# A change to a kernel

A Trainium2 kernel in Tile. Each change is traced through the code before it is run; then its result is given, and at the end why.

## The inputs

From the reference program:

~~~python
D_MODEL = 1024
BATCH = 1
SEQ = 512
DEPTH = 2
GRID_W = 64
CTX_LEN = 256
N_HEADS = 8
HEAD_DIM = 64
V_DIM = 2 * HEAD_DIM
QK_W = N_HEADS * 2 * HEAD_DIM
ATTN_W = N_HEADS * V_DIM
Q_BLOCK = 128
ROPE_BASE = 10000.0
ROPE_AXIS_DIM = HEAD_DIM // 2
SSM_W = D_MODEL // 2
SSM_GROUP = 16
SSM_GROUPS = SSM_W // SSM_GROUP
SSM_STATE = 64
N_GROUPS = 4
EXPERTS_PER_GROUP = 8
N_EXPERTS = N_GROUPS * EXPERTS_PER_GROUP
TOP_K = 2
EXPERT_HIDDEN = D_MODEL // 2
MOE_BLOCK = 128
KVU_W = QK_W + ATTN_W + SSM_W
IN_W = KVU_W + QK_W + 2 * D_MODEL
ALPHA = (2.0 * DEPTH) ** 0.25
BETA = (8.0 * DEPTH) ** -0.25
LN_EPS = 1e-5
MOD_INIT = 0.5
kernel_name = 'hybrid_diffattn_s5_hmoe_prefix_trunk'
~~~

The reference program's inputs, by name, type and shape:

~~~text
x: float32 [1, 512, 1024]
c: float32 [1, 1024]
ctx: float32 [1, 256, 1024]
c_ctx: float32 [1024]
w_mod: float32 [2, 1024, 6144]
b_mod: float32 [2, 6144]
w_in: float32 [2, 1024, 5632]
lam_q1: float32 [2, 64]
lam_k1: float32 [2, 64]
lam_q2: float32 [2, 64]
lam_k2: float32 [2, 64]
subln_g: float32 [2, 128]
ssm_a_re: float32 [2, 2, 32, 64]
ssm_a_im: float32 [2, 2, 32, 64]
ssm_log_dt: float32 [2, 2, 32]
ssm_b_re: float32 [2, 2, 32, 64, 16]
ssm_b_im: float32 [2, 2, 32, 64, 16]
ssm_c_re: float32 [2, 2, 32, 16, 64]
ssm_c_im: float32 [2, 2, 32, 16, 64]
ssm_d: float32 [2, 512]
w_glu: float32 [2, 512, 512]
b_glu: float32 [2, 512]
w_pa: float32 [2, 1024, 1024]
w_ps: float32 [2, 512, 1024]
w_o: float32 [2, 1024, 1024]
ln1_g: float32 [2, 1024]
ln1_b: float32 [2, 1024]
router_g_w: float32 [2, 1024, 4]
router_g_b: float32 [2, 4]
router_e_w: float32 [2, 1024, 32]
router_e_b: float32 [2, 32]
moe_w1: float32 [2, 32, 1024, 512]
moe_w3: float32 [2, 32, 1024, 512]
moe_w2: float32 [2, 32, 512, 1024]
ln2_g: float32 [2, 1024]
ln2_b: float32 [2, 1024]
~~~

## The kernel

This version passes the check below. Parts that the changes do not touch are left out, as marked.

~~~python
import math
from contextlib import ExitStack
from itertools import chain
import numpy as np
import concourse.bass as bass
from concourse import mybir
F32 = mybir.dt.float32
F32R = mybir.dt.float32r
I32 = mybir.dt.int32
AF = mybir.ActivationFunctionType
ALU = mybir.AluOpType
AX = mybir.AxisListType
PSUM = bass.MemoryType.PSUM
DRAM = bass.MemoryType.DRAM
P = 128
D = 1024
LAT = 512
CTX = 256
TOK = LAT + CTX
DEPTH = 2
NH = 8
G = 32
NST = 64
GC = 16
STEP = 8
NBLK = TOK // STEP
NCTXB = CTX // STEP
NE = 32
FF = 512
LN_EPS = 1e-5
SMALL = 64
BIG = 128
MAXBIG = (23, 15)
NCH = tuple(NE + b for b in MAXBIG)
ALPHA = (2.0 * DEPTH) ** 0.25
GELU_C = math.sqrt(2.0 / math.pi)
TWO_PI_1 = 6.28125
TWO_PI_2 = 0.0019350051879882812
TWO_PI_3 = 2.0 * math.pi - 6.28125 - 0.0019350051879882812
ROUND = 12582912.0
CHAN = list(range(2, 10)) + [10 + 3 * j + i for j in range(4) for i in range(2)]
def _layout(inp):
    a = {}
    c = np.ascontiguousarray
    a["x"] = c(inp["x"].reshape(LAT, D))
    a["ctx"] = c(inp["ctx"].reshape(CTX, D))
    a["c"] = c(np.stack([inp["c"].reshape(D), inp["c_ctx"]]))
    a["w_mod"] = c(inp["w_mod"].reshape(DEPTH, P, 8, 24, 256).transpose(0, 3, 1, 2, 4).reshape(DEPTH, 24, P, 2048))
    a["b_mod"] = c(inp["b_mod"])
    a["b_modc"] = c(inp["b_mod"].reshape(DEPTH, 48, P).transpose(0, 2, 1))
    w = inp["w_in"]
    wk, wv, wu, wq, wga, wgs = np.split(w, [1024, 2048, 2560, 3584, 4608], axis=2)
    def pairs(t):
        return t.reshape(DEPTH, D, 4, 4, 2, 2, 16).transpose(0, 1, 2, 5, 3, 4, 6).reshape(DEPTH, D, 4, 256)
    cols = [wu.reshape(DEPTH, D, 2, 256), wga.reshape(DEPTH, D, 4, 256), wgs.reshape(DEPTH, D, 4, 256)]
    kq = [pairs(wk), pairs(wq), wv.reshape(DEPTH, D, 4, 256)]
    cols.append(np.stack(kq, axis=3).reshape(DEPTH, D, 12, 256))
    w = np.concatenate(cols, axis=2)
    w = w.reshape(DEPTH, 8, P, 22, 256).transpose(0, 3, 2, 1, 4)
    a["w_in"] = c(w.reshape(DEPTH, 22, P, 2048))
    w = w[:, CHAN].reshape(DEPTH, len(CHAN), P, 8, 2, P).transpose(0, 1, 4, 2, 3, 5)
    a["w_in"][:, CHAN] = w.reshape(DEPTH, len(CHAN), 2, P, 1024).transpose(0, 1, 3, 2, 4).reshape(DEPTH, len(CHAN), P, 2048)
    a["lam"] = c(np.stack([inp["lam_q1"], inp["lam_k1"], inp["lam_q2"], inp["lam_k2"]], axis=1))
    a["subln"] = c(inp["subln_g"].reshape(DEPTH, P, 1))
    for n in ("a_re", "a_im"):
        a["s_" + n] = c(inp["ssm_" + n].transpose(0, 1, 3, 2).reshape(DEPTH, P, G))
    a["s_dt"] = c(inp["ssm_log_dt"])
    for n in ("b_re", "b_im"):
        a["s_" + n] = c(inp["ssm_" + n].transpose(0, 1, 3, 2, 4).reshape(DEPTH, P, G * GC))
    for n in ("c_re", "c_im"):
        a["s_" + n] = c(inp["ssm_" + n].transpose(0, 1, 4, 2, 3).reshape(DEPTH, P, G * GC))
    a["s_d"] = c(inp["ssm_d"].reshape(DEPTH, 8, 4, GC).transpose(0, 2, 3, 1))
    for n, kk in (("w_glu", 4), ("w_ps", 4), ("w_pa", 8)):
        nn = inp[n].shape[2] // P
        t = inp[n].reshape(DEPTH, kk, P, nn, P).transpose(0, 3, 2, 1, 4)
        if kk == 4:
            t = t.reshape(DEPTH, nn // 2, 2, P, 4, P).transpose(0, 1, 3, 2, 4, 5)
        a[n] = c(t.reshape(DEPTH, -1, P, 8 * P))
    a["w_o"] = c(inp["w_o"].reshape(DEPTH, 8, P, 4, 256).transpose(0, 3, 2, 1, 4).reshape(DEPTH, 4, P, 2048))
    a["b_glu"] = c(inp["b_glu"].reshape(DEPTH, 4, P).transpose(0, 2, 1))
    for n in ("ln1_g", "ln1_b", "ln2_g", "ln2_b"):
        a[n] = c(inp[n])
    rw = np.concatenate([inp["router_g_w"], inp["router_e_w"]], axis=2)
    a["rw"] = c(rw.reshape(DEPTH, 8, P, 36).transpose(0, 2, 1, 3).reshape(DEPTH, P, 8 * 36))
    a["rb"] = c(np.concatenate([inp["router_g_b"], inp["router_e_b"]], axis=1))
    for n in ("moe_w1", "moe_w3", "moe_w2"):
        a[n] = c(inp[n])
# ... lines 88 to 104 left out
    row = np.repeat(np.arange(rows, dtype=f32), 64)
    col = np.tile(np.arange(64, dtype=f32), rows)
    inv = f32(1.0) / (f32(10000.0) ** (np.arange(0, 32, 2, dtype=f32) / f32(32)))
    ang = np.concatenate([row[:, None] * inv, col[:, None] * inv], axis=-1).T
# ... lines 109 to 111 left out
def bc(ap, shape):
    return ap.to_broadcast(shape)
class Tags:
    def __init__(self, pool, bufs):
        self.p, self.bufs = pool, bufs
    def tile(self, shape, dtype, name, tag, bufs=None):
        return self.p.tile(shape, dtype, name=name, tag=tag, bufs=bufs or self.bufs[tag])
class Trunk:
    def __init__(self, ctx, tc, a):
# ... lines 121 to 123 left out
        self.cp = ctx.enter_context(tc.tile_pool(name="cp", reuse_waits="tile", bufs=1))
        self.dp = ctx.enter_context(tc.tile_pool(name="dp", reuse_waits="tile", bufs=1, space=DRAM))
# ... lines 126 to 130 left out
        self.ident, self.tri, self.sel2, self.eye16 = k[:, 0:128], k[:, 128:256], k[:, 256:258], k[:, 272:288]
# ... lines 132 to 137 left out
        self.d_mod = dp.tile([DEPTH, 2, 6 * D], F32, name="d_mod")
# ... lines 139 to 144 left out
        self.d_h = [dp.tile([n, D], F32, name=f"d_h{l}") for l, n in enumerate((TOK, LAT))]
        self.d_f = [dp.tile([2 * n, D], F32, name=f"d_f{l}") for l, n in enumerate((TOK, LAT))]
        self.nsplit = 0
    def pool(self, es, name, bufs=1, **kw):
        if "space" not in kw:
            kw["reuse_waits"] = "tile"
        return es.enter_context(self.tc.tile_pool(name=name, bufs=bufs, **kw))
    def fill(self, n=1):
        while n and self.fillers:
            try:
                next(self.fillers[0])
                n -= 1
            except StopIteration:
                self.fillers.pop(0)
    def split(self, hi, lo, src, eng=None):
        nc = self.nc
        nc.scalar.activation(hi, src, AF.Copy)
        (eng or nc.gpsimd).tensor_tensor(lo, src, hi.bitcast(F32), op=ALU.subtract)
    def exp(self, pool, x):
        v = self.nc.vector
        shp = [x.shape[0], x.shape[1]]
        n, r = (pool.tile(shp, F32, name=t, tag=t) for t in ("exp_n", "exp_r"))
        ni = pool.tile(shp, I32, name="exp_i", tag="exp_i")
        v.tensor_scalar(x, x, 88.0, -110.0, ALU.min, ALU.max)
        v.tensor_scalar(n, x, 1.0 / math.log(2.0), ROUND, ALU.mult, ALU.add)
        v.tensor_scalar(n, n, ROUND, -127.0, ALU.subtract, ALU.max)
        v.scalar_tensor_tensor(r, n, -0.693359375, x, ALU.mult, ALU.add)
        v.scalar_tensor_tensor(r, n, 2.12194440054690583e-4, r, ALU.mult, ALU.add)
        v.tensor_scalar(n, n, 127.0, 8388608.0, ALU.add, ALU.mult)
        v.tensor_copy(ni, n)
        v.tensor_scalar(x, r, 1.0 / 5040, None, ALU.mult)
        for k in (720, 120, 24, 6, 2, 1):
            v.scalar_tensor_tensor(x, x, 1.0 / k, r, ALU.add, ALU.mult)
        v.scalar_tensor_tensor(x, x, 1.0, ni.bitcast(F32), ALU.add, ALU.mult)
    def mod_init(self, l0_only=False):
        nc, cp, a = self.nc, self.cp, self.a
        cr = cp.tile([P, 2, 8], F32, name="cr")
        nc.sync.dma_start(cr, a["c"].rearrange("v (p k) -> p v k", k=8))
        th = cp.tile([P, 2, 8], F32, name="cth")
        nc.scalar.activation(th, cr, AF.Tanh, scale=0.5)
        nc.vector.tensor_scalar(th, th, 0.5, 0.5, ALU.mult, ALU.add)
        self.cv = cp.tile([P, 8, 32], F32, name="cv")
        nc.vector.memset(self.cv, 0.0)
        nc.vector.tensor_tensor(self.cv[:, :, 0:2].rearrange("p k v -> p v k"), cr, th, op=ALU.mult)
        self.modc, self.bmc = [], []
        for l in range(DEPTH):
            self.modc.append(cp.tile([P, 16, 2], F32, name=f"modc{l}"))
            b = cp.tile([P, 16], F32, name=f"bmc{l}")
            nc.sync.dma_start(b, a["b_modc"][l][:, 0:16])
            nc.vector.tensor_scalar(b[:, 8:16], b[:, 8:16], 1.0, None, ALU.add)
            self.bmc.append(b)
    def mod_chunk(self, l, n):
        nc, a = self.nc, self.a
        raws = []
        for h in range(2):
            raw = self.wr.tile([P, 4, 256], F32, name="raw", tag="raw")
            nc.sync.dma_start(raw, a["w_mod"][l, n][:, h * 1024:(h + 1) * 1024].rearrange("p (k c) -> p k c", c=256))
            raws.append(raw)
        ps = self.pp.tile([P, 512], F32, name="mps", tag=self.mtags[0])
        for k in range(8):
            j = k % 4
            nc.tensor.matmul(ps[32 * j:32 * j + 32, 0:256], self.cv[:, k, :], raws[k // 4][:, k % 4], start=k < 4, stop=k >= 4)
        part = self.mp.tile([P, 256], F32, name="mpart", tag="mpart")
        nc.vector.tensor_copy(part, ps[:, 0:256])
# ... lines 209 to 237 stand in the diff
        if n < 8:
            for h in range(2):
                nc.tensor.matmul(pc[:, 2 * h:2 * h + 2], part[:, h * 128:(h + 1) * 128], self.sel2, start=True, stop=True)
            nc.vector.tensor_tensor(self.modc[l][:, 2 * n:2 * n + 2], pc[:, 0:4].rearrange("p (h v) -> p h v", v=2),
                                    bc(self.bmc[l][:, 2 * n:2 * n + 2, None], [P, 2, 2]), op=ALU.add)
        else:
            bt = self.mp.tile([2, 256], F32, name="mbt", tag="mbt")
            nc.sync.dma_start(bt, a["b_mod"][l:l + 1, n * 256:(n + 1) * 256].to_broadcast([2, 256]))
            nc.tensor.matmul(pc[0:2, 0:256], self.sel2, part, start=True, stop=True)
            row = self.mp.tile([2, 256], F32, name="mrow", tag="mrow")
            nc.vector.scalar_tensor_tensor(row, pc[0:2, 0:256], 1.0 if 16 <= n < 20 else 0.0, bt, ALU.add, ALU.add)
            nc.sync.dma_start(self.d_mod[l][:, n * 256:(n + 1) * 256], row)
    def mod_chunks(self, l, lo, hi):
        for n in range(lo, hi):
            self.mod_chunk(l, n)
            yield
    def make_hx(self, l):
        nc, a, pp = self.nc, self.a, self.pp
        self.hh = self.hp.tile([P, 8, TOK], F32R, name="hh")
        self.hl = self.hp.tile([P, 8, TOK], F32R, name="hl")
        xs = []
        for t in range(6):
            x = self.xp.tile([P, D], F32, name=f"x{t}", tag=f"x{t}")
            if l == 0:
                src = a["ctx"][t * P:(t + 1) * P] if t < 2 else a["x"][(t - 2) * P:(t - 1) * P]
            else:
                src = self.d_x[1][t * P:(t + 1) * P]
            nc.sync.dma_start(x, src)
            xs.append(x)
        for k in range(8):
            h = self.xp.tile([P, TOK], F32, name="h32", tag="h32", bufs=2)
            pc = pp.tile([P, 512], F32, name="tc", tag="pj")
            for t in range(2):
                nc.tensor.transpose(pc[:, t * P:(t + 1) * P], xs[t][:, k * P:(k + 1) * P], self.ident)
            pl = pp.tile([P, 512], F32, name="tl", tag="pj")
            for t in range(4):
                nc.tensor.transpose(pl[:, t * P:(t + 1) * P], xs[2 + t][:, k * P:(k + 1) * P], self.ident)
            m = self.modc[l]
            nc.vector.tensor_scalar(h[:, 0:CTX], pc[:, 0:CTX], m[:, 8 + k, 1:2], m[:, k, 1:2], ALU.mult, ALU.add)
            nc.vector.tensor_scalar(h[:, CTX:TOK], pl, m[:, 8 + k, 0:1], m[:, k, 0:1], ALU.mult, ALU.add)
            self.split(self.hh[:, k], self.hl[:, k], h, nc.vector if k % 2 else nc.gpsimd)
    def w_chunk(self, src, pool=None, tag="w{}"):
        nc = self.nc
        hi, lo = [], []
        n = 256
        for h in range(src.shape[1] // 1024):
            raw = self.wr.tile([P, 4, 256], F32, name="raw", tag="raw")
            nc.sync.dma_start(raw.rearrange("p k c -> p (k c)"), src[:, h * 1024:(h + 1) * 1024])
            wh = (pool or self.wp).tile([P, 4, 256], F32R, name="wh", tag=tag.format("h", h))
            wl = (pool or self.wp).tile([P, 4, 256], F32R, name="wl", tag=tag.format("l", h))
            self.split(wh, wl, raw)
            hi += [wh[:, k] for k in range(4)]
            lo += [wl[:, k] for k in range(4)]
        return hi, lo
# ... lines 292 to 294 left out
        nc.tensor.matmul(ps, ah, bh, start=first, stop=False)
        nc.tensor.matmul(ps, ah, bl, start=False, stop=False)
        nc.tensor.matmul(ps, al, bh, start=False, stop=last)
    def proj_t(self, ps, w, lo, hi):
        for k in range(8):
            self.mm3(ps, (w[0][k], w[1][k]), (self.hh[:, k, lo:hi], self.hl[:, k, lo:hi]), k == 0, k == 7)
# ... lines 301 to 304 left out
    def ssm_params(self, l):
# ... lines 306 to 310 left out
        are, aim, dt = t32("are"), t32("aim"), t32("dt")
        nc.scalar.dma_start(are, a["s_a_re"][l])
        nc.scalar.dma_start(aim, a["s_a_im"][l])
        for d in range(2):
            nc.scalar.dma_start(dt[64 * d:64 * d + 64], a["s_dt"][l, d:d + 1].to_broadcast([64, G]))
# ... lines 316 to 322 left out
        v.tensor_tensor(er, are, dt, op=ALU.mult)
# ... lines 324 to 345 left out
        v.tensor_tensor(t1, are, are, op=ALU.mult)
# ... lines 347 to 351 left out
        v.tensor_tensor(t1, am, are, op=ALU.mult)
# ... lines 353 to 367 left out
        for h in (1, 2, 4):
            yr, yi = (bc(t[:, h:h + 1], [P, h, G]) for t in (pr, pi))
# ... lines 370 to 377 left out
        for i, t in enumerate((pr, pi)):
# ... lines 379 to 384 left out
            self.p9.append(p9)
            self.pw.append(pw)
# ... lines 387 to 390 left out
        frb, fib = bc(fr[:, :, None], [P, G, GC]), bc(fi[:, :, None], [P, G, GC])
# ... lines 392 to 395 left out
    def ssm_in(self, ch, eng):
        nc, pp, st = self.nc, self.pp, self.st
# ... lines 398 to 401 left out
        x = [bc(self.bb[i][:, g0:g0 + 4, None, :], shp) for i in range(2)]
        y = [bc(self.pw[i][:, :, g0:g0 + 4].rearrange("p s g -> p g s")[:, :, :, None], shp) for i in range(2)]
        self.cmul(W[0], W[1], x[0], x[1], y[0], y[1], tmp, eng)
        B = []
        for i in range(2):
# ... lines 407 to 411 left out
            B.append(b)
        return B
    def ssm_v(self, ch, B):
        nc, pp = self.nc, self.pp
# ... lines 416 to 437 left out
    def ssm_kern(self, ch, eng):
        nc, pp, st = self.nc, self.pp, self.st
# ... lines 440 to 443 left out
        x = [bc(self.cm[i][:, g0:g0 + 4, None, :], shp) for i in range(2)]
        y = [bc(self.p9[i][:, :, g0:g0 + 4].rearrange("p s g -> p g s")[:, :, :, None], shp) for i in range(2)]
# ... lines 446 to 455 left out
        ps = pp.tile([P, 512], F32, name="Lps", tag="s")
# ... lines 457 to 470 left out
        nc, pp, st = self.nc, self.pp, self.st
# ... lines 472 to 480 left out
        ps = pp.tile([P, 512], F32, name="Yps", tag="s")
# ... lines 482 to 497 left out
        nc, pp = self.nc, self.pp
# ... lines 499 to 508 left out
        ps = self.pp.tile([P, 512], F32, name="Ups", tag="s")
        uj = st.tile([NBLK, 8, 64], F32, name="uj", tag="uj", bufs=2)
        nc.sync.dma_start(uj, self.d_u.rearrange("(j s) n -> j s n", s=8)[:, :, 64 * ch:64 * ch + 64])
        ug = st.tile([NBLK, 4, 8, GC], F32, name="ug", tag="ug", bufs=2)
        nc.gpsimd.tensor_copy(ug.rearrange("p g s c -> p s g c"), uj.rearrange("p s (g c) -> p s g c", c=GC))
        for g in range(4):
            nc.tensor.transpose(ps[:, g * NBLK:(g + 1) * NBLK], ug[:, g].rearrange("p s c -> p (s c)"), self.ident[0:NBLK, 0:NBLK])
        nc.vector.tensor_copy(self.U[:, 4 * ch:4 * ch + 4].rearrange("p g j -> p (g j)"), ps[:, 0:4 * NBLK])
    def mixers(self, l, own):
        nc, a, tc, pool = self.nc, self.a, self.tc, self.pool
        lo = self.segs(l)[0][0]
        with ExitStack() as es:
            self.pp = Tags(pool(es, "pp1", space=PSUM), {"pj": 3, "s": 3, "T": 1, "O": 1})
            self.mtags = "T", "O"
            self.gp = pool(es, "gp")
            with ExitStack() as e1:
                self.sp = pool(e1, "ssm_p")
                with ExitStack() as et:
                    self.spt = pool(et, "ssm_pt", side="right")
                    self.ssm_params(l)
                self.sd = self.sp.tile([P, 8], F32, name="sd")
                nc.vector.memset(self.sd, 0.0)
                for j in range(4):
                    nc.scalar.dma_start(self.sd[32 * j:32 * j + GC], a["s_d"][l, j])
                eu = pool(e1, "ssm_u")
                with ExitStack() as e2:
                    self.st = pool(e2, "ssm_t", side="right")
                    engs = [nc.gpsimd if ch in (2, 5, 7) else nc.vector for ch in range(8)]
                    B = [self.ssm_in(ch, engs[ch]) for ch in range(3)]
                    with ExitStack() as ex:
                        self.xp = pool(ex, "xp", side="right")
                        if own:
                            self.mod_init()
                            for n in range(8):
                                self.mod_chunk(l, n)
                        self.make_hx(l)
                    self.U = eu.tile([P, G, NBLK], F32, name="U")
# ... lines 546 to 553 stand in the diff
                    self.fill(1)
                    for ch in range(8):
                        self.u_turn(ch)
                        self.ssm_v(ch, B[ch])
                        self.fill(ch % 2)
                self.st = st = pool(e1, "ssm_o", side="right")
                self.gbufs = 3
                self.E = [st.tile([P, 4, 15, GC], F32, name=f"E{i}") for i in range(2)]
                for t in self.E:
                    nc.gpsimd.memset(t, 0.0)
                K = [self.ssm_kern(ch, nc.gpsimd) for ch in range(2)]
                self.ssm_scan(nc.vector)
                K.append(self.ssm_kern(2, nc.gpsimd))
                self.fill(7)
                for ct in range(4):
                    Yj = st.tile([NBLK, 8, P], F32, name="Yj", tag="Yj")
                    for h in range(2):
                        ch = 2 * ct + h
                        if ch + 3 < 8:
                            K.append(self.ssm_kern(ch + 3, nc.gpsimd if ch == 2 else nc.vector))
                        self.ssm_out(ch, *K[ch], Yj[:, :, 64 * h:64 * h + 64])
                        self.fill(1)
                    y = st.tile([P, NBLK, 8], F32, name="y", tag="y")
                    for sh in range(2):
                        ps = self.pp.tile([P, 512], F32, name="ytp", tag="s")
                        for s in range(4):
                            nc.tensor.transpose(ps[:, s * NBLK:(s + 1) * NBLK], Yj[:, 4 * sh + s], self.ident[0:NBLK, 0:NBLK])
                        nc.scalar.copy(y[:, :, 4 * sh:4 * sh + 4].rearrange("p j s -> p s j"), ps[:, 0:4 * NBLK].rearrange("p (s j) -> p s j", s=4))
                    y = y.rearrange("p j s -> p (j s)")[:, lo:]
                    t = st.tile([P, TOK], F32, name="yt", tag="yt")
                    self.gelu(y, t[:, lo:])
                    nc.sync.dma_start(self.d_y[ct][:, lo:], y)
            self.glu(l)
    @staticmethod
    def both(a, b):
        for i, _ in enumerate(a):
            next(b, None)
            if i % 2:
                next(b, None)
            yield
        yield from b
    def gates(self, l):
        nc, a = self.nc, self.a
        lo = self.segs(l)[0][0]
        for q, n4 in ((q, n4) for q in (1, 0) for n4 in range(4)):
            for n in range(2):
                w = self.w_pair(a["w_in"][l, 2 + 4 * q + n4][:, n * 1024:(n + 1) * 1024])
                g = self.gp.tile([P, TOK], F32, name="gt", tag="gt", bufs=1)
                for s0, s1 in self.segs(l):
                    ps = self.pp.tile([P, 512], F32, name="gps", tag="pj")
                    self.proj_t(ps[:, 0:s1 - s0], w, s0, s1)
                    nc.scalar.activation(g[:, s0:s1], ps[:, 0:s1 - s0], AF.Tanh, scale=0.5)
                nc.gpsimd.tensor_scalar(g[:, lo:], g[:, lo:], 0.5, 0.5, ALU.mult, ALU.add)
                nc.sync.dma_start(self.d_gate[q, 2 * n4 + n][:, lo:], g[:, lo:])
                yield
    def lam(self, l, lam_init):
        nc, ap = self.nc, self.ap
        r = ap.tile([P, 4, 64], F32, name="lamr")
        nc.scalar.dma_start(r.rearrange("p i d -> p (i d)"), self.a["lam"][l].rearrange("i d -> (i d)")[None, :].to_broadcast([P, 256]))
        e = ap.tile([P, 2], F32, name="lame")
        pr = ap.tile([P, 2, 64], F32, name="lamp")
        rr = r.rearrange("p (i t) d -> p i t d", t=2)
        nc.vector.tensor_tensor(pr, rr[:, :, 0], rr[:, :, 1], op=ALU.mult)
        nc.vector.tensor_reduce(e, pr, axis=AX.X, op=ALU.add)
        self.exp(ap, e)
        self.lamc = ap.tile([P, 1], F32, name="lamc")
        nc.vector.tensor_tensor(self.lamc, e[:, 0:1], e[:, 1:2], op=ALU.subtract)
        nc.vector.tensor_scalar(self.lamc, self.lamc, lam_init, None, ALU.add)
    def w_load(self):
        if self.wsrc:
            raw = self.wr.tile([P, 1024], F32, name="raw", tag="raw")
            self.nc.sync.dma_start(raw, self.wsrc.pop(0))
            self.wraw.append(raw)
    def w_split(self):
        if self.wraw:
            wh = self.wp.tile([P, 1024], F32R, name="wh", tag="wh")
            wl = self.wp.tile([P, 1024], F32R, name="wl", tag="wl")
            self.split(wh, wl, self.wraw.pop(0))
            self.wready.append((wh, wl))
            self.w_load()
    def w_views(self, n):
        wh, wl = self.wready.pop(0)
        return [[t[:, i * n:(i + 1) * n] for i in range(1024 // n)] for t in (wh, wl)]
# ... lines 637 to 640 left out
    def group(self, l, j):
        nc, pp, bp = self.nc, self.pp, self.bp
        cos, sin = self.rope[:, 0], self.rope[:, 1]
        self.parts[j] = {}
        for which in "kq":
            sc = 0.125 if which == "q" else 1.0
            lo = CTX if which == "q" and l == DEPTH - 1 else 0
            hi = [bp.tile([P, TOK], F32R, name=f"fh{n}", tag=f"fh{n}", bufs=2) for n in range(2)]
            lw = [bp.tile([P, TOK], F32R, name=f"fl{n}", tag=f"fl{n}", bufs=2) for n in range(2)]
            f, t = ([bp.tile([P, LAT], F32, name=f"{m}{n}", tag=f"{m}{n}") for n in range(2)] for m in ("f", "rt"))
            for n in range(2):
                w = self.w_views(P)
                p_ = pp.tile([P, 512], F32, name="qkps", tag="pj")
                for k in range(8):
                    self.mm3(p_, (w[0][k], w[1][k]), (self.hh[:, k, CTX:], self.hl[:, k, CTX:]), k == 0, k == 7)
                    if k == 3:
                        yield
# ... lines 658 to 661 left out
                yield
                nc.vector.scalar_tensor_tensor(f[n], p_, sc, cos, ALU.mult, ALU.mult)
                nc.vector.scalar_tensor_tensor(t[1 - n], p_, sc, sin, ALU.mult, ALU.mult)
                if lo == 0:
                    p_ = pp.tile([P, 512], F32, name="qkpc", tag="pj")[:, 0:CTX]
                    self.proj_t(p_, w, 0, CTX)
                    yield
                    nc.scalar.activation(hi[n][:, 0:CTX], p_, AF.Copy, scale=sc)
                    nc.vector.scalar_tensor_tensor(lw[n][:, 0:CTX], p_, sc, hi[n][:, 0:CTX].bitcast(F32), ALU.mult, ALU.subtract)
            for n in range(2):
                nc.gpsimd.tensor_tensor(f[n], f[n], t[n], op=ALU.subtract if n == 0 else ALU.add)
            self.later += [lambda n=n, hi=hi, lw=lw, f=f: self.split(hi[n][:, CTX:], lw[n][:, CTX:], f[n], nc.vector if n else nc.gpsimd) for n in range(2)]
            self.parts[j][which] = hi, lw
        w = [a + b for a, b in zip(self.w_views(256), self.w_views(256))]
        v = [[bp.tile([P, 6, P], F32R, name=n, tag=n, bufs=3) for n in ("vh", "vl")] for h in range(2)]
        self.parts[j]["v"] = v
        for t in range(6):
# ... lines 679 to 682 left out
            yield
# ... lines 684 to 686 left out
    def stack(self, l, h):
        nc, bp = self.nc, self.bp
        (kh, kl), (qh, ql) = (self.parts[h // 2][n] for n in "kq")
        lo = CTX if l == DEPTH - 1 else 0
        out = []
        for name, src, lo in (("KH", kh + kh, 0), ("KL", kl + kl, 0), ("Q", qh + ql, lo)):
            t = bp.tile([P, 2, TOK], F32R, name=name, tag=name, bufs=2)
# ... lines 694 to 697 left out
            out.append(t)
        self.heads[h] = out
    def attention(self, l, lam_init, eh, ea):
        nc, a = self.nc, self.a
        with ExitStack() as es:
            pp = self.pp = Tags(self.pool(es, "pp2", space=PSUM), {"pj": 2, "S": 2, "T": 1, "O": 1})
            self.mtags = "pj", "pj"
            bp = self.bp = self.ap = self.pool(es, "bp")
            self.rope = bp.tile([P, 2, LAT], F32, name="rope")
            nc.sync.dma_start(self.rope, a["rope"])
            self.lam(l, lam_init)
            sub = bp.tile([P, 1], F32, name="sub")
            nc.scalar.dma_start(sub, a["subln"][l])
            nc.vector.tensor_scalar(sub, sub, 1.0 - lam_init, None, ALU.mult)
            es.enter_context(self.tc.manual_schedule())
            self.heads, self.parts = {}, {}
            self.wsrc = [a["w_in"][l, 10 + 3 * j + c][:, n * 1024:(n + 1) * 1024] for j in range(4) for c in (0, 1, 2) for n in range(2)]
            self.wraw, self.wready, self.later = [], [], []
            self.w_load()
            self.w_load()
            self.w_split()
            for _ in self.group(l, 0):
                pass
            self.tick()
            self.stack(l, 0)
            self.stack(l, 1)
            units = []
            for h in range(NH):
                for t0, nk in ((CTX, 6), (CTX + 256, 6)) + (((0, 2),) if l < DEPTH - 1 else ()):
                    pair = {"h": h, "t0": t0, "nk": nk}
                    units += [(pair, 0), (pair, 1)]
            per = len(units) // 4
            more, quota = None, 0
            prev = done = last = None
            for u, (p, s) in enumerate(units + [(None, 0)] * 4):
                j, i = divmod(u, per)
                if i == 0:
                    for _ in more or ():
                        pass
                    if j == 3:
                        eh.close()
                        at = self.pool(ea, "at", side="right")
                        self.ath, self.atl = (at.tile([P, 8, TOK], F32R, name=n) for n in ("ath", "atl"))
                    more = self.group(l, j + 1) if j < 3 else self.heads_back(l) if j == 3 else iter(())
                half, nq = per // 2, 12 if l == 0 else 10
                if j >= 3:
                    steps = 2
                elif i < half:
                    steps = (i + 1) * nq // half - i * nq // half
                else:
                    k = i - half
                    steps = 5 * k // (half - 1) - 5 * (k - 1) // (half - 1) if k else 0
                cur = self.scores(p, s) if p else None
                if done:
                    self.values(done)
                if last:
                    self.norm2(last, sub)
                if steps > 0:
                    next(more, None)
                if cur:
                    self.soften(cur)
                if done:
                    self.norm1(done)
                if prev:
# ... lines 762 to 769 stand in the diff
                if p and s == 1 and p is units[(p["h"] + 1) * per // 2 - 1][0] and p["h"] + 2 < NH:
                    while "q" not in self.parts[p["h"] // 2 + 1]:
                        next(more)
                    self.tick()
                    self.stack(l, p["h"] + 2)
            while self.fillers:
                self.fill(1)
    def scores(self, p, s):
        nc, bp = self.nc, self.bp
        KH, KL, Q = self.heads[p["h"]]
        q0, nkey = p["t0"] + s * P, p["nk"] * P
        cur = {"pair": p, "s": s, "p": [], "z": [], "S": []}
        for m in range(2):
            S = self.pp.tile([P, 1024], F32, name="S", tag="S")
            for c0 in range(0, nkey, 512):
                c1 = min(c0 + 512, nkey)
                nc.tensor.matmul(S[:, c0:c1], Q[:, m, q0:q0 + P], KH[:, m, c0:c1], start=True, stop=False)
                nc.tensor.matmul(S[:, c0:c1], Q[:, m, q0:q0 + P], KL[:, m, c0:c1], start=False, stop=True)
            nm = bp.tile([P, 1], F32, name="nm", tag="nm", bufs=4)
            nc.vector.tensor_reduce(nm, S[:, 0:nkey], axis=AX.X, op=ALU.max, negate=True)
            e = bp.tile([P, TOK], F32, name=f"p{m}", tag=f"p{m}", bufs=2 - m)
            z = bp.tile([P, 1], F32, name="z", tag="z", bufs=4)
            nc.scalar.activation(e[:, 0:nkey], S[:, 0:nkey], AF.Exp, bias=nm, accum_out=z)
            cur["p"].append(e[:, 0:nkey])
            cur["z"].append(z)
            cur["S"].append(S)
        return cur
    def soften(self, cur):
        nc, bp = self.nc, self.bp
        (p0, p1), r = cur["p"], []
        for m in range(2):
            r.append(bp.tile([P, 1], F32, name="rz", tag="rz", bufs=4))
            nc.vector.reciprocal(r[m], cur["z"][m])
        nc.vector.tensor_tensor(r[1], r[1], self.lamc, op=ALU.mult)
        nc.vector.tensor_scalar(p1, p1, r[1], None, ALU.mult)
        nc.vector.scalar_tensor_tensor(p0, p0, r[0], p1, ALU.mult, ALU.subtract)
    def turn(self, u, cur):
        nc, bp, p, s = self.nc, self.bp, u["pair"], u["s"]
        if s == 0:
            p["ah"] = bp.tile([P, 6, 256], F32R, name="ah", tag="ah")
            p["al"] = bp.tile([P, 6, 256], F32R, name="al", tag="al")
        for k0 in range(0, p["nk"], 4):
# ... lines 812 to 814 left out
            else:
                T = u["S"][1][:, 768:1024] if cur is None else cur["S"][1][:, 768:1024]
# ... lines 817 to 820 left out
    def values(self, p):
        nc, bp = self.nc, self.bp
# ... lines 823 to 826 left out
        p["o"] = bp.tile([P, 256], F32, name="o", tag="o")
        p["sq"] = bp.tile([P, 256], F32, name="sq", tag="sq")
        nc.scalar.copy(p["o"], O[:, 0:256])
        nc.scalar.activation(p["sq"], O[:, 0:256], AF.Square)
    def norm1(self, p):
# ... lines 832 to 834 left out
        r = self.bp.tile([P, 2], F32, name="hr", tag="hr", bufs=2)
        nc.vector.tensor_scalar(r, O[:, 256:258], 1.0 / P, LN_EPS, ALU.mult, ALU.add)
        nc.gpsimd.tensor_tensor(r, r, bc(self.mhalf, [P, 2]), op=ALU.pow)
# ... lines 838 to 847 left out
    def heads_back(self, l):
        lo = self.segs(l)[0][0]
        for h in range(6):
            o = self.bp.tile([P, TOK], F32, name="oh", tag="fh0", bufs=2)
            self.nc.sync.dma_start(o[:, lo:], self.d_o[h][:, lo:])
            yield
# ... lines 854 to 856 left out
    def row(self, pool, name, src, tag=None):
        t = pool.tile([P, D], F32, name=name, tag=tag or name)
        self.nc.sync.dma_start(t, src.to_broadcast([P, D]))
        return t
    def modrow(self, pool, l, v, sec, name, tag=None):
        return self.row(pool, name, self.d_mod[l][v:v + 1, sec * D:(sec + 1) * D], tag)
    def w_pair(self, src):
        nc = self.nc
        raw = self.wr.tile([P, 8, P], F32, name="raw", tag="raw")
        nc.sync.dma_start(raw.rearrange("p k c -> p (k c)"), src)
        wh = self.wp.tile([P, 8, P], F32R, name="wh", tag="wh")
        wl = self.wp.tile([P, 8, P], F32R, name="wl", tag="wl")
        self.split(wh, wl, raw)
        return [wh[:, k] for k in range(8)], [wl[:, k] for k in range(8)]
    def glu(self, l):
        nc, pp, a = self.nc, self.pp, self.a
        with ExitStack() as es:
# ... lines 874 to 880 left out
            for ct in range(4):
# ... lines 882 to 884 left out
                gs.append(y)
# ... lines 886 to 898 left out
            for n in range(8):
                if n % 2 == 0:
                    w = self.w_pair(a["w_ps"][l, n // 2])
                    self.fill(1)
# ... lines 903 to 912 left out
        nc, pp, a = self.nc, self.pp, self.a
        lo = self.segs(l)[0][0]
# ... lines 915 to 942 left out
    def out_proj(self, l, g1, w):
        nc, pp, a, op = self.nc, self.pp, self.a, self.op
        tiles = list(range(6) if l == 0 else range(2, 6))
# ... lines 946 to 959 left out
        nc.sync.dma_start(rb, a["rb"][l:l + 1].to_broadcast([P, 36]))
        lng = self.row(op, "lng", a["ln1_g"][l:l + 1])
        lnb = self.row(op, "lnb", a["ln1_b"][l:l + 1])
# ... lines 963 to 1004 left out
            for t in tiles[0:2]:
                chunk(c, t)
        for i, t in enumerate(tiles):
            if i >= 2:
                load(t)
            for c in range(0 if i >= 2 else 2, 4):
                chunk(c, t)
            if i:
                finish(tiles[i - 1])
        finish(tiles[-1])
        self.lgs = lgs
    def merge(self, l, ea):
        with ExitStack() as es:
            self.pp = Tags(self.pool(es, "pp3", space=PSUM), {"pj": 4, "T": 2, "O": 2})
            wo = self.pool(es, "wo")
            mm = self.pool(es, "mm")
            self.mh = mm.tile([P, 8, TOK], F32R, name="mh")
            self.ml = mm.tile([P, 8, TOK], F32R, name="ml")
            self.branches(l)
            w = [self.w_chunk(self.a["w_o"][l, c], wo, f"wo{c}" + "{}{}") for c in range(2)]
            g1 = {v: self.modrow(wo, l, v, 2, f"g1{v}") for v in ((1, 0) if l == 0 else (0,))}
            ea.close()
            self.op = self.pool(es, "op", side="right")
            self.out_proj(l, g1, w)
    def dense(self, l, lam_init, alone=False):
        own = l == 0 or alone
        with ExitStack() as es, ExitStack() as ea, ExitStack() as eh:
            self.wr = self.pool(es, "wr", 2)
            self.wp = self.pool(es, "wp", 3)
            self.mp = self.pool(es, "mp", 1)
# ... lines 1035 to 1041 stand in the diff
        nc, pp, rp, rt = self.nc, self.pp, self.rp, self.rt
        v = nc.vector
        nt = 6 if l == 0 else 4
        lg = self.lgs[:, 6 - nt:6]
        el = lg[:, :, 4:36].rearrange("p t (g e) -> p t g e", e=8)
        def tl(shape, name, pool=None, dt=F32):
            return (pool or rt).tile([P] + list(shape), dt, name=name)
        def first_max(vals, n, name, pool=None):
            m = tl([nt], name + "m", pool)
            v.tensor_reduce(m, vals, axis=AX.X, op=ALU.max)
            c = tl([nt, n], name + "c")
            v.tensor_tensor(c, vals, bc(m[:, :, None], [P, nt, n]), op=ALU.is_equal)
            v.scalar_tensor_tensor(c, c, -1000.0, bc(self.iota[:, None, 0:n], [P, nt, n]), ALU.mult, ALU.add)
            mi = tl([nt], name + "i")
            v.tensor_reduce(mi, c, axis=AX.X, op=ALU.min)
            v.tensor_tensor(c, c, bc(mi[:, :, None], [P, nt, n]), op=ALU.is_equal)
            return m, c
        gm, G_ = first_max(lg[:, :, 0:4], 4, "rg")
        t4 = tl([nt, 4, 8], "t4")
        v.tensor_tensor(t4, el, bc(G_[:, :, :, None], [P, nt, 4, 8]), op=ALU.mult)
        es = tl([nt, 8], "es")
        v.tensor_reduce(es, t4.rearrange("p t g e -> p t e g"), axis=AX.X, op=ALU.add)
        m1, O1 = first_max(es, 8, "r1")
        es2 = tl([nt, 8], "es2")
        v.scalar_tensor_tensor(es2, O1, -3.0e38, es, ALU.mult, ALU.add)
        m2, O2 = first_max(es2, 8, "r2")
        E = []
        for i, O in enumerate((O1, O2)):
            e = tl([nt, 4, 8], f"E{i}")
            v.tensor_tensor(e, bc(G_[:, :, :, None], [P, nt, 4, 8]), bc(O[:, :, None, :], [P, nt, 4, 8]), op=ALU.mult)
            E.append(e.rearrange("p t g e -> p t (g e)"))
# ... lines 1073 to 1093 left out
        for i in range(2):
            v.tensor_tensor_scan(inc[:, i], bc(self.ones[:, 0:1], [P, NE]), R[:, 2 * i], 0.0, ALU.mult, ALU.add)
# ... lines 1096 to 1103 left out
        v.tensor_tensor(pb, pos[:, 0:n_].rearrange("p (t e) -> p t e", e=NE), bc(base[:, None, :], [P, nt, NE]), op=ALU.add)
# ... lines 1105 to 1108 left out
        hi, lo, tid = tl([2, nt], "hi"), tl([2, nt], "lo"), tl([nt], "tid")
        v.tensor_scalar(hi, sl, 0.5, 1.0 / P, ALU.add, ALU.mult)
        v.tensor_scalar(hi, hi, 0.5, ROUND, ALU.subtract, ALU.add)
        v.tensor_scalar(hi, hi, ROUND, None, ALU.subtract)
        v.scalar_tensor_tensor(lo, hi, -float(P), sl, ALU.mult, ALU.add)
# ... lines 1114 to 1116 left out
        for i in range(2):
            for t in range(nt):
# ... lines 1119 to 1121 left out
                v.tensor_scalar(oh[:, 0], self.iota[:, 0:nch], hi[:, i, t:t + 1], tid[:, t:t + 1], ALU.is_equal, ALU.mult)
                v.tensor_scalar(oh[:, 1], self.iota[:, 0:nch], hi[:, i, t:t + 1], -float((2 - i) * nt * P), ALU.is_equal, ALU.mult)
# ... lines 1124 to 1159 left out
        v.tensor_tensor(ge.rearrange("p (t g) -> p t g", g=4), lg[:, :, 0:4], bc(gm[:, :, None], [P, nt, 4]), op=ALU.subtract)
# ... lines 1161 to 1170 left out
    def experts(self, l):
        nc, tc, pp, a = self.nc, self.tc, self.pp, self.a
# ... lines 1173 to 1176 left out
        S = SMALL
        def load(i, hi, engines=None):
            kw = {} if engines is None else {"engines": engines}
            return nc.values_load(self.regs[0:1, i:i + 1], min_val=0, max_val=hi, skip_runtime_bounds_check_because=why, **kw)
        ns, nb, nm, npair = load(o, NE), load(o + 1, nbig), load(o + 2, NE), load(o + 3, nbig)
        wk = self.wk
        AH, AL, W = ({n: [self.Ap.tile([P, 2048], dt, name=f"{t}{n}_{h}") for h in range(2)] for n in "132"}
# ... lines 1184 to 1186 left out
        xT = wk.tile([P, 8, S], F32, name="xT")
# ... lines 1188 to 1207 left out
        def xsmall(i):
            r = slice(S * (i % 2), S * (i % 2) + S)
# ... lines 1210 to 1216 left out
        def turn_small(i):
            if i < NE:
                x, ident = xsmall(i)
                xp = pp.tile([P, 512], F32, name="xp", tag="x")
                for k in range(8):
                    nc.tensor.transpose(xp[:, k * S:(k + 1) * S], x[:, k * P:(k + 1) * P], ident)
# ... lines 1223 to 1231 left out
        class Small:
            def __init__(me, i):
                me.i = i
            def h(me):
                hp = []
                for n in range(2):
                    h = pp.tile([P, 512], F32, name="hs", tag=f"hs{n}")
                    for k in range(8):
                        for j in range(2):
                            f0 = (k % 4) * 512 + j * 256
                            nc.tensor.matmul(h[S * j:S * j + S, 0:256], xT[:, k], W["13"[n]][k // 4][:, f0:f0 + 256], start=k == 0, stop=k == 7)
                    hp.append(h[:, 0:256])
# ... lines 1244 to 1251 left out
            def gt(me):
# ... lines 1253 to 1255 left out
                me.gT = wk.tile([P, 4, S], F32, name="gT", tag="gT", bufs=1)
                nc.vector.tensor_copy(me.gT.rearrange("p k s -> p (k s)"), gp[:, 0:4 * S])
            def y(me):
                yp = pp.tile([P, 1024], F32, name="yp", tag="y")
                for kt in range(4):
                    for j in range(2):
                        f0 = (kt % 2) * D + j * 512
                        nc.tensor.matmul(yp[S * j:S * j + S, 0:512], me.gT[:, (kt % 2) * 2 + kt // 2], W["2"][kt // 2][:, f0:f0 + 512], start=kt == 0, stop=kt == 3)
                y = wk.tile([P, D], F32, name="y", tag="y", bufs=1)
                nc.scalar.copy(y[0:S, 0:512], yp[0:S, 0:512])
                nc.vector.tensor_copy(y[0:S, 512:1024], yp[S:2 * S, 0:512])
                scatter(y, me.i, S)
        class Big:
            def __init__(me, i):
                me.i = i
            def h(me):
                hp = []
                for q, n in enumerate("13"):
# ... lines 1274 to 1278 left out
                    hp.append(h)
# ... lines 1280 to 1362 left out
    def combine(self, l, out):
        nc, a, cb = self.nc, self.a, self.cb
        tiles = list(range(6)) if l == 0 else list(range(2, 6))
        g2, lng, lnb = self.rows2
        for i, t in enumerate(tiles):
# ... lines 1368 to 1370 left out
            for c in range(2):
                yc = cb.tile([P, D], F32, name=f"cy{c}", tag=f"cy{c}", bufs=6)
                nc.sync.dma_start(yc, self.d_f[l][(c * len(tiles) + i) * P:(c * len(tiles) + i + 1) * P])
                y.append(yc)
# ... lines 1375 to 1384 left out
    def moe(self, l, out):
        tc = self.tc
        with ExitStack() as es:
            self.rp = es.enter_context(tc.tile_pool(name="rp2", reuse_waits="tile", bufs=1))
            with ExitStack() as e2:
                self.pp = e2.enter_context(tc.tile_pool(name="ppm", reuse_waits="tile", bufs=1, space=PSUM))
# ... lines 1391 to 1395 left out
                self.rows2 = g2, *(self.row(self.rp, n, self.a[n][l:l + 1]) for n in ("ln2_g", "ln2_b"))
# ... lines 1397 to 1400 left out
    def trunk(self, out):
        for l in range(DEPTH):
# ... lines 1403 to 1411 left out
def kernel(**inputs):
# ... lines 1413 to 1424 left out
    return r.results[0]["out_0_dram"].reshape(1, LAT, D)
~~~

## The check

Each version is built for the chip and then run in the instruction-level simulator with its race detector on. The run must end, and the outputs must be finite and agree with the reference within bounds. A version can fail by a data race, a semaphore race, a deadlock, NaN or inf, wrong values, a read of memory that it has not written, or a refusal by the build. The simulator fills memory that was never written with NaN and refuses most reads of bytes that still belong to an earlier tile. Tile gives a tile its slot at its first write; tiles of one tag take their slots in the order in which the code first writes them, while other ready work may be reordered; a deadlock over slots is found when the kernel is built.

## Change 1, to the kernel above

~~~diff
--- before.py
+++ after.py
@@ -209,29 +209,28 @@
         self.mod_out(l, n, part, self.pp.tile([P, 512], F32, name="mpc", tag=self.mtags[1]))
     def mod_pipe(self, l, lo, hi):
         nc, a = self.nc, self.a
-        raws, before = [], None
-        for n in range(lo, hi + 3):
-            if n < hi:
-                r = []
-                for h, tag in enumerate(("wh", "wl")):
-                    r.append(self.wp.tile([P, 4, 256], F32, name="mraw", tag=tag))
-                    nc.sync.dma_start(r[h], a["w_mod"][l, n][:, h * 1024:(h + 1) * 1024].rearrange("p (k c) -> p k c", c=256))
-                raws.append((n, r))
-            if len(raws) > 2 or n >= hi:
-                cur = raws.pop(0) if raws else None
-                if cur:
-                    m, r = cur
+        raw = done = ready = ps = None
+        for n in range(2 * lo, 2 * hi + 3):
+            if ready:
+                self.mod_out(l, *ready)
+            if done:
+                part = self.mp.tile([P, 256], F32, name="mpart", tag="mpart")
+                nc.vector.tensor_copy(part, done[1][:, 0:256])
+            ready = (done[0], part, done[1][:, 256:512]) if done else None
+            done = None
+            if raw:
+                i, h = divmod(n - 1, 2)
+                if h == 0:
                     ps = self.pp.tile([P, 512], F32, name="mps", tag=self.mtags[0])
-                    for k in range(8):
-                        j = k % 4
-                        nc.tensor.matmul(ps[32 * j:32 * j + 32, 0:256], self.cv[:, k, :], r[k // 4][:, k % 4], start=k < 4, stop=k >= 4)
-                if before:
-                    self.mod_out(l, *before)
-                before = None
-                if cur:
-                    part = self.mp.tile([P, 256], F32, name="mpart", tag="mpart")
-                    nc.vector.tensor_copy(part, ps[:, 0:256])
-                    before = m, part, ps[:, 256:512]
+                for j in range(4):
+                    nc.tensor.matmul(ps[32 * j:32 * j + 32, 0:256], self.cv[:, 4 * h + j, :], raw[:, j], start=h == 0, stop=h == 1)
+                if h == 1:
+                    done = i, ps
+            raw = None
+            if n < 2 * hi:
+                i, h = divmod(n, 2)
+                raw = self.bp.tile([P, 4, 256], F32, name="mraw", tag="mraw")
+                nc.sync.dma_start(raw, a["w_mod"][l, i][:, h * 1024:(h + 1) * 1024].rearrange("p (k c) -> p k c", c=256))
             yield
     def mod_out(self, l, n, part, pc):
         nc, a = self.nc, self.a
@@ -546,8 +545,6 @@
                     self.V = pool(e1, "ssm_v").tile([P, 2, G, NBLK], F32, name="V")
                     self.u_proj(l)
                     mods = [self.mod_chunks(l, 8, 24)] if own else []
-                    if l == 0:
-                        mods.append(self.mod_chunks(1, 0, 8))
                     self.fillers = [self.both(self.gates(l), chain(*mods))]
                     for ch in range(3, 8):
                         B.append(self.ssm_in(ch, engs[ch]))
@@ -762,8 +759,7 @@
                     self.turn(prev, cur)
                 for _ in range(steps - 1):
                     next(more, None)
-                if j >= 3:
-                    self.fill(2)
+                self.fill(1)
                 last = done
                 done = prev["pair"] if prev and prev["s"] == 1 else None
                 prev = cur
@@ -1035,7 +1031,7 @@
             self.hp = self.pool(eh, "hp", side="right")
             self.mixers(l, own)
             if l == 0:
-                self.fillers.append(self.mod_pipe(1, 8, 24))
+                self.fillers.append(self.mod_pipe(1, 0, 24))
             self.attention(l, lam_init, eh, ea)
             self.merge(l, ea)
     def route(self, l):
~~~

### Trace

1. Hunks in order.
 - `mod_pipe` is rewritten in half-chunk trips. Raw data moves from `self.wp` tags `wh`/`wl` to `self.bp` tag `mraw` (4 KiB). `ps` keeps tag `self.mtags[0]` but is now held over several yields.
 - `mixers` drops `self.mod_chunks(1, 0, 8)`.
 - `attention` calls `self.fill(1)` on every unit instead of `self.fill(2)` for `j >= 3`.
 - `dense` appends `mod_pipe(1, 0, 24)` instead of `(1, 8, 24)`.

2. Index walk of `mod_pipe(1, 0, 24)`, `range(0, 51)`.
 - n=0 loads chunk 0, half 0. n=1 has `divmod(0, 2)` = (0, 0), allocates ps_0 and multiplies with `cv[:, 0..3]`. It then loads half 1.
 - n=2 uses `cv[:, 4..7]` and sets `done`. n=3 copies part_0, allocates ps_1 and runs its first half. n=4 runs `mod_out(1, 0, ...)`.
 - In the middle, n=25 loads chunk 12, half 1, and uses half 0. At the end, n=47 loads chunk 23, half 1; n=48 multiplies; n=49 copies; n=50 calls `mod_out`.
 - No chunk is lost or repeated, and `part` is always set before `ready` names it.

3. Does the accumulation survive the yield between halves? Each `j` writes its own 32-partition quadrant, with start at h=0 and stop at h=1. The Trainium skill's PSUM page says a first-flag matmul clears bits only over its bank and the quadrants written. Other tiles have other banks while ps_i lives. `mod_out` starts new groups in columns 256 on only after columns 0:256 are finished and copied, so no open sum is cleared.

4. Is `modc[1]` complete for layer 1? Chunks 0..7 take the `n < 8` branch and fill columns 0..15. `while self.fillers: self.fill(1)` drains the generator before attention ends, and `make_hx(1)` comes later. `d_mod[1]` rows come from chunks 8..23 in the same generator. `cv` and `bmc` were made by `mod_init` in layer 0. The removed mixer filler therefore has a replacement before its readers. With `own` true, `both` can draw 16 + 8 = 24 items in 16 gate turns, enough for the remaining 16 chunks.

5. Is `raw` safe with one `mraw` slot? Each trip issues its matmuls on the old raw before the next DMA overwrites the slot. Tile orders that reuse. `self.bp` exists before the first fill in `attention`, and the generator is drained inside its scope.

6. Space: named `bp` tiles give rope 4, fh/fl 24, f/rt 8, vh/vl 18, KH/KL/Q 36, p0/p1 9, ah/al 12, o/sq 2 and lamr/lamp 1.5, or 114.5 KiB. `hp` adds 48, `wr` 8, `wp` 24 and `mp` 3, for 197.5 KiB. Adding `mraw` gives 201.5 KiB. `cp` shows about 2 to 3 KiB more, and small tiles under 1 KiB. In bytes the main terms are 117248 + 49152 + 8192 + 24576 + 3072 + 4096 = 206336, against roughly 212992 usable. Tiles in omitted lines prevent a full sum. What is printed fits, with a thin margin.

7. Pool `pp2` has `"pj": 2`, and `mtags` is `"pj", "pj"`. The other tags take S 2 × 2 banks, T 1 and O 1, so all 8 banks are used. How many `pj` tiles does the new pipe hold?
 - ps_0 is first written at n=1 and last used by `mod_out` at n=4. ps_1 is first written at n=3. From n=3 to n=4 the pipe alone needs both slots, as it does again at each later odd trip until the chunks run out.
 - The old pipe also overlapped two, but within one trip, and ran only when `j >= 3`, after `for _ in more` had finished the last `group`.

8. Who else uses `pj` at that moment? For l=0, `per` = 12, `half` = 6 and `nq` = 12, so `steps` is 2 in units 0..5.
 - Printed `group` yields per n are: after k==3 of `qkps`, after k==7, and after `qkpc`. Four passes make 12.
 - Unit 0 takes yields 0, 1; unit 1 takes 2, 3; unit 2 takes 4, 5; unit 3 takes 6, 7. Yield 7 leaves the first q `qkps` complete but unread, since its two `scalar_tensor_tensor` reads come after the yield.
 - With the pipe starting at unit 0, unit 3's `fill(1)` is n=3. It writes ps_1 while ps_0 awaits `mod_out` and q's `qkps` awaits its reads. Three tiles are live over two slots.

9. Could leftover gate fillers shift the phase past this? At every unit boundary in the 12-yield section some `qkps` or `qkpc` is live. The pipe needs two slots on each odd trip from n=3, so a small shift only moves the collision. `qkpc` is live after yields 2, 5, 8 and 11.

10. Does the wait resolve? ps_1 waits for a slot.
 - Freeing q's `qkps` needs its vector reads in unit 4. In code order these follow `scores`, whose `tensor_reduce` needs S matmuls queued on TensorE behind ps_1's matmul.
 - Freeing ps_0 needs `mod_out(0)`, whose matmuls come later still on TensorE.
 - With code order kept, the circle is TensorE at ps_1, then VectorE at the `nm` reduce, then TensorE's S matmul behind ps_1.
 - If the scheduler moved the unrelated `qkps` reads and `mod_out` forward, there would be no data cycle. However, this section enters `self.tc.manual_schedule()` and uses `self.tick()`. Its `turn`, `norm1`, `norm2` and `later` placement is written for a fixed order. The precise semantics are not printed, so this is the main uncertainty.

11. Correction to step 7: the old code was safe through the position of its fill as well as its trip shape. Both guards have gone.

12. Forecast: indices, accumulation flags and layer-1 data hold. Space is a lesser risk. The first fault expected is slot exhaustion of `pj` at the fourth unit, where ps_1 waits on releases standing behind it. The build should find this as a deadlock. A pass would require reordering inside the manually scheduled region.

Verdict before the run: it deadlocks (chance of passing: 32 in 100).

### Result

The version deadlocked.

~~~text
DeadlockException: Deadlock detected!
Tile mps_5195 (needed by I-5196, InstMatmult from kernel.py::226) is waiting for a slot of tag 'pj' of pool 'pp2' (bufs=2); all of that tag's slots are held by mps_4980, qkps_5131.
Tile mraw_5200 (needed by I-5201, InstDMACopy from kernel.py::233) is waiting for a slot of tag 'mraw' (without tag= or offset=, a tile's tag is its name) of pool 'bp' (bufs=1); all of that tag's slots are held by mraw_5074.
If the tiles on a line above must be live at the same time, raise bufs= for their tag or give some of them another tag.
  line 1418, in kernel: with tile.TileContext(nc) as tc:
~~~

## Trying a fix

Steps 7, 8 and 10 found this fault. `mps_5195` is ps_1 at trip n=3; `mps_4980` is ps_0 awaiting `mod_out`, and `qkps_5131` is the unread q projection, filling both `pj` slots. The later wait for `mraw_5074` follows from it.

~~~diff
--- before.py
+++ after.py
@@ -210,13 +210,9 @@
     def mod_pipe(self, l, lo, hi):
         nc, a = self.nc, self.a
-        raw = done = ready = ps = None
-        for n in range(2 * lo, 2 * hi + 3):
+        raw = ready = ps = None
+        for n in range(2 * lo, 2 * hi + 2):
             if ready:
                 self.mod_out(l, *ready)
-            if done:
-                part = self.mp.tile([P, 256], F32, name="mpart", tag="mpart")
-                nc.vector.tensor_copy(part, done[1][:, 0:256])
-            ready = (done[0], part, done[1][:, 256:512]) if done else None
-            done = None
+            ready = None
             if raw:
                 i, h = divmod(n - 1, 2)
@@ -226,5 +222,7 @@
                     nc.tensor.matmul(ps[32 * j:32 * j + 32, 0:256], self.cv[:, 4 * h + j, :], raw[:, j], start=h == 0, stop=h == 1)
                 if h == 1:
-                    done = i, ps
+                    part = self.mp.tile([P, 256], F32, name="mpart", tag="mpart")
+                    nc.vector.tensor_copy(part, ps[:, 0:256])
+                    ready = i, part, ps[:, 256:512]
             raw = None
             if n < 2 * hi:
~~~

The copy moves to trip 2i+2 and `mod_out` to the start of trip 2i+3, ahead of ps_{i+1}'s first matmul. The pipe then holds one `pj` tile and the printed part of `group` one more, so every slot wait points backwards in code order. `mpart` is still read before its next write, and the last `mod_out` falls at n=49. No bytes are added. The risk left is a `pj` tile in left-out lines of `group` or `norm2`, or a fault hidden by the deadlock. Chance of passing: 80 in 100.

The patched version passed the check.

The run confirms that the build finds slots for the pipe beside `group` and that the check's data tests pass; the patched version was not run on a chip. The patch cures the fault and keeps half-chunk trips and `self.fill(1)` in every unit. It gives up the trip between the second-half matmuls and the `part` copy.

## Why change 1 failed

The deciding rule is the tag's: tiles live at once in the fixed code order may not outnumber its `bufs`, counted over both generators that draw on it, when the releases stand behind the blocked write. Before the change the fill ran only at `j >= 3`, after `for _ in more` had finished the last `group`, so both `pj` slots were free for modulation.

On a chip. The build stops while the instructions are being ordered, so no program exists and nothing reaches a chip.

The trace in hindsight. The forecast was right, and steps 7 and 8 decided it with their count of live tiles.

Step 11 is false in "as well as its trip shape". The old trip also wrote a new `ps` before `mod_out(l, *before)`, two `pj` tiles at once, so beside a live `qkps` it would have needed three. Only the fill's position protected it.

The result settles step 10's doubt that reordering inside the manual region might free a slot; the exact circle there stays a guess. The patched version passed the build, so the thin margin of step 6, which rested on left-out lines, holds with `mraw` in `bp`.

To carry over. When a filler generator is moved into units where another generator holds tiles of the same tag across yields, count the live tiles of both at each call against `bufs`, and look whether each release stands behind the blocked write in a manually ordered region.
